# A change to a kernel

A Trainium2 kernel in raw Bass. Each change is traced through the code before it is run; then its result is given, and at the end why.

## The inputs

From the reference program:

~~~python
D_MODEL = 1024
BATCH = 1
SEQ = 256
DEPTH = 2
DEC_BATCH = 8
DEC_SEQ = 4
PAST_LEN = 2048
PAGE_SIZE = 128
CHUNK = 128
A_GROUPS = 8
A_GROUP_DIM = 128
D_A = A_GROUPS * A_GROUP_DIM
D_B = D_MODEL
CONV_W = 31
N_MEM = 256
M_HEADS = 4
M_HEAD_DIM = 256
D_M = M_HEADS * M_HEAD_DIM
PEER_HEADS = 8
PEER_KEY_DIM = 128
PEER_HALF = PEER_KEY_DIM // 2
N_KEYS = 128
N_EXPERTS = N_KEYS * N_KEYS
PEER_TOPK = 16
PEER_BLOCK = 256
EPS = 1e-6
SPLITS = [D_A, 2 * D_A, 2 * D_A + D_B, 2 * D_A + 2 * D_B, 2 * D_A + 2 * D_B + D_M,
          2 * D_A + 2 * D_B + D_M + D_MODEL, 2 * D_A + 2 * D_B + D_M + 2 * D_MODEL]
D_IN = 2 * D_A + 2 * D_B + D_M + 3 * D_MODEL
kernel_name = 'hybrid_sgu_conformer_peer_decoder_step'
_drawn_inputs = setup_inputs
def setup_inputs(seed: int = 0) -> dict:
    key = jax.random.key(seed)
    ks = iter(jax.random.split(key, 40))
    f32 = jnp.float32
    def nrm(shape, scale):
        return jax.random.normal(next(ks), shape, f32) * scale
    def gain(shape):
        return 1.0 + 0.05 * jax.random.normal(next(ks), shape, f32)
    return {
        'x_prompt': nrm((BATCH, SEQ, D_MODEL), 1.0),
        'x_sample': nrm((DEC_BATCH, DEC_SEQ, D_MODEL), 1.0),
        'mem_prompt': nrm((BATCH, N_MEM, D_MODEL), 1.0),
        'cache_mem_k': nrm((DEPTH, DEC_BATCH, N_MEM, M_HEADS, M_HEAD_DIM), 1.0),
        'cache_mem_v': nrm((DEPTH, DEC_BATCH, N_MEM, M_HEADS, M_HEAD_DIM), 1.0),
        'state_conv': nrm((DEPTH, DEC_BATCH, CONV_W - 1, D_B), 0.5),
        'norm_mix_g': gain((DEPTH, D_MODEL)),
        'w_in': nrm((DEPTH, D_MODEL, D_IN), D_MODEL ** -0.5),
        'a_ln_g': gain((DEPTH, D_A)),
        'a_ln_b': nrm((DEPTH, D_A), 0.02),
        'a_ws': nrm((DEPTH, A_GROUPS, CHUNK, CHUNK), 0.5 * CHUNK ** -0.5),
        'a_bs': gain((DEPTH, A_GROUPS, CHUNK)),
        'b_conv_w': nrm((DEPTH, CONV_W, D_B), CONV_W ** -0.5),
        'b_conv_b': nrm((DEPTH, D_B), 0.02),
        'b_ln_g': gain((DEPTH, D_B)),
        'b_ln_b': nrm((DEPTH, D_B), 0.02),
        'mem_norm_g': gain((DEPTH, D_MODEL)),
        'w_mem_k': nrm((DEPTH, D_MODEL, D_M), D_MODEL ** -0.5),
        'w_mem_v': nrm((DEPTH, D_MODEL, D_M), D_MODEL ** -0.5),
        'w_o_a': nrm((DEPTH, D_A, D_MODEL), D_A ** -0.5),
        'w_o_b': nrm((DEPTH, D_B, D_MODEL), D_B ** -0.5),
        'w_o_m': nrm((DEPTH, D_M, D_MODEL), D_M ** -0.5),
        'w_out': nrm((DEPTH, D_MODEL, D_MODEL), 0.5 * D_MODEL ** -0.5),
        'norm_ffn_g': gain((DEPTH, D_MODEL)),
        'peer_wq': nrm((DEPTH, D_MODEL, PEER_HEADS * PEER_KEY_DIM), D_MODEL ** -0.5),
        'peer_keys': nrm((DEPTH, PEER_HEADS, 2, N_KEYS, PEER_HALF), PEER_HALF ** -0.5),
        'peer_u': nrm((DEPTH, N_EXPERTS, D_MODEL), D_MODEL ** -0.5),
        'peer_v': nrm((DEPTH, N_EXPERTS, D_MODEL), (PEER_HEADS * PEER_TOPK) ** -0.5),
        'final_norm_g': gain((D_MODEL,)),
    }
def setup_inputs(seed=0):
    import zlib
    import numpy as np
    out = dict(_drawn_inputs(seed))
    spreads = {}
    factors = {'a_ln_b': 2.787,
     'a_bs': 4.172,
     'b_conv_b': 4.812,
     'b_ln_g': 3.731,
     'b_ln_b': 8.0,
     'norm_ffn_g': 3.812}
    for name, (base, spread) in spreads.items():
        noise = np.random.default_rng([zlib.crc32(name.encode()), seed]).standard_normal(out[name].shape)
        drawn = base * np.exp(spread * noise) if base else spread * noise
        out[name] = __import__('jax').numpy.asarray(drawn.astype(out[name].dtype))
    for name, factor in factors.items():
        out[name] = (out[name] * factor).astype(out[name].dtype)
    return out
~~~

## The kernel

This version passes the check below. Parts that the changes do not touch are left out, as marked.

~~~python
from contextlib import ExitStack
import numpy as np
import concourse.bass as bass
from concourse import mybir
F32 = mybir.dt.float32
U32 = mybir.dt.uint32
ALU = mybir.AluOpType
ACT = mybir.ActivationFunctionType
AX = mybir.AxisListType
P = 128
DEPTH = 2
D = 1024
KB = D // P
# ... lines 14 to 16 left out
CONV_W = 31
# ... lines 18 to 21 left out
PH, NK, TOPK = 8, 128, 16
NEXP = NK * NK
NEG = -3.0e38
PORTIONS = 2 * DEPTH
COLS = (P, P + T_S)
TB = ((0,), (1, 2))
GROUPS = (4, 5)
STEPS = (8, 10)
FIRST = [sum(STEPS[i % 2] for i in range(m)) for m in range(PORTIONS + 1)]
NSTEP = FIRST[PORTIONS]
PAIRS = 8
SLOTS = 5
SCORE_SLOTS = 10
GROUP = []
# ... lines 36 to 59 left out
PER = dict(
# ... lines 61 to 68 left out
    conv=(1, 1), pe_csum=(1, 1), cd=(1, 1), csq=(1, 1), pe_csq=(1, 1), cvar=(1, 1), rt_c=(1, 1), cn=(1, 1), yb=(8, 8),
    pe_mg=(24, 0), pe_proj=(0, 24), gsig=(6, 24), mg=(6, 24), pe_mt=(2, 0), mt=(2, 0), pe_out=(4, 4), xo=(4, 4),
# ... lines 71 to 79 stand in the diff
               "ua": ("pe_ua", i + 1), "out": ("pe_out", i + 1), "wq": ("pe_wq", i + 1)}[kind]
    return name, at(name, m, k)
# ... lines 82 to 118 left out
PLACE = []
# ... lines 120 to 141 left out
    place = PLACE[m % 2]
# ... lines 143 to 153 left out
def build(nc, x_in, consts_in, mem_in, cache_in, state_in, w_in, small_in, vecs_in, fing_in, ws_in, wss_in,
          keys_in, uv_in, y_out, memk_out, memv_out, convp_out, convs_out, vn_out):
    with ExitStack() as ctx:
        def sb(name, shape, dt=F32):
            return ctx.enter_context(nc.sbuf_tensor(name, shape, dt))
        def sem(name):
            return ctx.enter_context(nc.semaphore(name))
        S = {name: sem("s_" + name) for name in tuple(PER) + RUN}
        w_landed = [sem(f"w_landed{i}") for i in range(RING)]
        uv_landed = [sem(f"uv_landed{i}") for i in range(SLOTS)]
# ... lines 164 to 169 stand in the diff
        k_stored, v_stored, k_landed, v_landed = sem("k_stored"), sem("v_stored"), sem("k_landed"), sem("v_landed")
        fing_landed, y_rows = sem("fing_landed"), sem("y_rows")
        spread_landed = sem("spread_landed")
        conv_stored, vn_stored, y_stored = sem("conv_stored"), sem("vn_stored"), sem("y_stored")
        sq_y, ms_y, rt_y, one_set = sem("sq_y"), sem("ms_y"), sem("rt_y"), sem("one_set")
        pe_last, u_landed = sem("pe_last"), sem("u_landed")
        uv_region = sb("uv", [P, 2 * SLOTS * 2 * D])
        uvbuf = [uv_region[:, 2 * D * i:2 * D * (i + 1)] for i in range(2 * SLOTS)]
        ring_region = sb("ring", [P, RING * 2 * D])
        ring = [ring_region[:, 2 * D * i:2 * D * (i + 1)] for i in range(RING)]
        kept_region = sb("kept", [P, len(KEPT) * 2 * D])
        kept = [kept_region[:, 2 * D * i:2 * D * (i + 1)] for i in range(len(KEPT))]
        keys_buf = sb("keys", [P, D])
        x = sb("x", [P, TILES, D])
        consts = sb("consts", [P, 2 * P + 32 + 16])
# ... lines 185 to 196 stand in the diff
        merged_flat = merged[:, :, :].rearrange("p c t -> p (c t)")
        prob = [merged_flat[:, M * i:M * (i + 1)] for i in range(2)]
        probT = [merged_flat[:, M * (2 + i):M * (3 + i)] for i in range(2)]
        osel = merged_flat[:, 4 * M:5 * M]
        merged_rows = merged_flat[:, 0:D]
# ... lines 202 to 226 left out
        pqT = phase[:, 0:KB * COLS[1]].rearrange("p (c t) -> p c t", c=KB)
        xnf_s = phase[0:T_S, KB * COLS[1]:KB * COLS[1] + D]
        fing = phase[:, 0:D]
        xnf_p = sb("xnf", [P, D])
        xnf = [xnf_p[:, :], xnf_s]
        scores = sb("scores", [P, SCORE_SLOTS, 256])
        pick = sb("pick", [P, 512 + 244])
        cand, rest, onehot = pick[:, 0:256], pick[:, 256:512], pick[:, 0:512]
# ... lines 235 to 238 left out
        top_v, top_if, cand_v, ab_f = cut(32), cut(32), cut(16), cut(32)
        pick_k = ab_f
        eid_f, gexp, gate, hid, gel = cut(16), cut(16), cut(32), cut(32), cut(32)
# ... lines 242 to 248 stand in the diff
        bnst = stat[:, 26:38]
        one, root_one = stat[:, 50:51], stat[:, 51:52]
# ... lines 251 to 256 left out
        ids = idx_u[:, 0:32]
        top_i = idx_u[:, 32:64]
        cand_i = idx_u[:, 64:80]
# ... lines 260 to 265 stand in the diff
        ROWS = (P, T_S)
        def landed(m, kind, i):
            if (m, kind, i) in EARLY:
                return early_landed[i], 16
            if (kind, i) in KEPT:
                return kept_landed[KEPT.index((kind, i))], 16 * (m // 2 + 1)
            if kind == "keys":
                return keys_landed, 16 * (m // 2 + 1)
            n = ITEM[m, kind, i]
            return w_landed[n % RING], 16 * (n // RING + 1)
        def dense(m, name):
            return turn[TURN[m % 2][name][0] % 3]
        def two(out, n):
            return out[:, :].rearrange("p (b c) -> p b c", b=2)[:, :, 0:n]
        def buf(m, kind, i):
            if (m, kind, i) in EARLY:
                return uvbuf[6 + i]
            if (kind, i) in KEPT:
                return kept[KEPT.index((kind, i))]
            return ring[ITEM[m, kind, i] % RING]
        @block.sync
        def _(sp):
            def load(m, kind, i):
# ... lines 289 to 291 left out
                if kind == "keys":
                    if m % 2 == 0:
                        if m:
                            sp.wait_ge(S["pe_sc"], at("pe_sc", m, 0))
                        sp.dma_start(keys_buf[:, :], keys_in[P * l:P * (l + 1), :]).then_inc(keys_landed, 16)
# ... lines 297 to 318 left out
            for m in range(PORTIONS):
                l, p = m // 2, m % 2
                rows_l = slice(P * l, P * (l + 1))
                if p == 0:
                    if m:
                        sp.wait_ge(S["yb"], at("yb", m, 0))
                        sp.wait_ge(S["pe_sgu"], at("pe_sgu", m, 0))
                        sp.wait_ge(S["pe_ffn"], at("pe_ffn", m, 0))
                    sp.dma_start(small[:, :], small_in[rows_l, :]).then_inc(small_landed, 16)
                    sp.dma_start(vecs[:, :], vecs_in[rows_l, :]).then_inc(small_landed, 16)
                for n, it in enumerate(items(m)):
# ... lines 330 to 339 left out
                    if p == 1 and n == 8:
                        sp.wait_ge(S["pe_xt"], at("pe_xt", m, 3))
                        sp.wait_ge(S["pe_sc"], at("pe_sc", m, 0))
# ... lines 343 to 356 left out
                        sp.dma_start(memv_out[rows_l, :], phase[:, 2 * D:4 * D]).then_inc(v_stored, 16)
                    if m == 0 and (kind, i) == ("mv", 0):
# ... lines 359 to 364 stand in the diff
                    if p == 0 and (kind, i) == ("out", 0):
                        sp.wait_ge(S["pe_sgu"], at("pe_sgu", m + 1, 0))
                        sp.dma_start(phase[:, 2 * D:4 * D], memv_out[rows_l, :]).then_inc(v_landed, 16)
                    if (kind, i) == (("mg", 2), ("ck", 5))[p]:
# ... lines 369 to 376 left out
            sp.wait_ge(S["pe_sc"], at("pe_sc", PORTIONS, 0))
# ... lines 378 to 392 left out
        @block.gpsimd
# ... lines 394 to 400 stand in the diff
                    pool.wait_ge(S["pe_glu"], at("pe_glu", 1, 4 * (t - 2)))
                if t >= SLOTS:
                    pool.wait_ge(S["v_used"], t - SLOTS + 1)
                if t == PAIRS * NSTEP - 1:
# ... lines 405 to 417 left out
            def mixing(m):
# ... lines 419 to 430 left out
                if p:
# ... lines 432 to 437 left out
                    nc.gpsimd.tensor_copy(seqz_own, yMA[:, :, P:P + T_S].rearrange("p b (n t) -> p n b t", n=NSEQ)).then_inc(S["qz"], 1)
# ... lines 439 to 459 left out
        def _(act):
            def A(out, in_, func, name, bias=0.0, scale=1.0, accum=None):
                ins = nc.scalar.activation(out, in_, func, bias=bias, scale=scale, **({} if accum is None else {"accum_out": accum}))
                return ins.then_inc(S[name], 1)
# ... lines 464 to 476 left out
            def mixing(m):
                l, p = m // 2, m % 2
                place, nt, tiles = PLACE[p], COLS[p], TB[p]
# ... lines 480 to 509 left out
                def weigh(h):
# ... lines 511 to 513 left out
                    A(prob[h % 2], s_bank[h % 2][:, 0:M], ACT.Exp, "pexp", bias=nmax[:, h % 2:h % 2 + 1], scale=HD ** -0.5,
                      accum=rsum[:, h % 2:h % 2 + 1])
# ... lines 516 to 538 left out
                def weigh_sample(j):
# ... lines 540 to 542 left out
                    A(prob[j], s_bank[j][:, 0:M], ACT.Exp, "pexp_s", bias=nmax[:, j:j + 1], scale=HD ** -0.5,
                      accum=rsum[:, j:j + 1])
# ... lines 545 to 657 left out
                if p == 0:
# ... lines 659 to 671 left out
                    for i in range(2):
                        yield place[f"mt{i}"]
                        act.wait_ge(S["pe_mt"], at("pe_mt", m, i + 1))
# ... lines 675 to 688 left out
                for i, t in enumerate(tiles):
                    r = ROWS[i]
                    act.wait_ge(S["xo"], at("xo", m, 4))
                    A(xnf[i], x[0:r, t], ACT.Square, "sq_f", accum=ssq[0:r, t:t + 1])
                for i, t in enumerate(tiles):
                    r = ROWS[i]
# ... lines 695 to 701 stand in the diff
                    act.wait_ge(S["pe_xt2"], at("pe_xt2", m, 3))
                    A(xnT[:, :, P:P + T_S], turn[2][:, 0:256].rearrange("p (k t) -> p k t", k=8), ACT.Copy, "xnt2")
                def score(k):
                    yield place[f"sc{k}"]
                    n = FIRST[m] + k
# ... lines 707 to 728 stand in the diff
                m, t, _, r0 = GROUP[gg]
                if i == 0:
                    act.wait_ge(S["xfrow"], at("xfrow", m + 1, 0))
                    if gg == 1:
                        act.wait_ge(S["pe_xt"], at("pe_xt", 1, 3))
                    if gg >= 2:
                        act.wait_ge(S["dots"], 2 * PAIRS * (gg - 1))
                ins = nc.scalar.activation(xrep[gg % 2][32 * i:32 * (i + 1), :], xnf[1 if t == 2 else 0][r0:r0 + 32], ACT.Copy)
                if i == 3:
# ... lines 738 to 744 stand in the diff
                act.wait_ge(S["scaled"], 2 * s + k // 4 + 1)
                if t >= 4:
# ... lines 747 to 752 left out
            def final(t, rows, groups):
                act.wait_ge(S["pe_sc"], at("pe_sc", PORTIONS, 0))
# ... lines 755 to 794 left out
        def _(dve):
# ... lines 796 to 810 left out
            def mixing(m):
                l, p = m // 2, m % 2
                place, nt, tiles = PLACE[p], COLS[p], TB[p]
# ... lines 814 to 993 left out
                            V.scalar_tensor_tensor(out=out, in0=gate_c, scalar=1.0, in1=own, op0=ALU.add, op1=ALU.mult).then_inc(S["mg"], 1)
# ... lines 995 to 997 left out
                            V.tensor_tensor(out, out, gate_c, ALU.add).then_inc(S["mg"], 1)
                def halves(row, n):
                    return row[:, 512 * n:512 * (n + 1)]
# ... lines 1001 to 1007 left out
                        V.scalar_tensor_tensor(out=out, in0=gate_j, scalar=1.0, in1=own, op0=ALU.add, op1=ALU.mult).then_inc(S["mg"], 1)
# ... lines 1009 to 1011 left out
                        V.tensor_tensor(out, out, gate_j, ALU.add).then_inc(S["mg"], 1)
# ... lines 1013 to 1061 left out
                def norm_c():
# ... lines 1063 to 1067 left out
                    dve.drain()
                    V.tensor_tensor(yB[:, :, 0:nt], yB[:, :, 0:nt], rb[:, 0:nt].unsqueeze(1).to_broadcast([P, KB, nt]), ALU.mult).then_inc(S["cn"], 1)
                if p == 0:
# ... lines 1071 to 1076 left out
                    if m == 0:
                        dve.drain()
# ... lines 1079 to 1103 left out
                for i in range(4):
                    yield place[f"out{i}"]
                    dve.wait_ge(S["pe_out"], at("pe_out", m, i + 1))
                    xs, got = x[:, p, 256 * i:256 * (i + 1)], dense(m, f"out{i}")
                    ins = V.scalar_tensor_tensor(out=xs, in0=got[:, 0:256], scalar=0.5, in1=xs, op0=ALU.mult, op1=ALU.add)
                    if p:
                        for g in range(4):
                            xs = x[0:T_S, 2, 256 * i + 64 * g:256 * i + 64 * (g + 1)]
# ... lines 1112 to 1122 stand in the diff
                    V.reciprocal(rstd[0:r, t:t + 1], rt[0:r, t:t + 1])
# ... lines 1124 to 1130 stand in the diff
            def top16(vals, idx, src, scratch):
                V.max(vals[:, 0:8], src)
                dve.drain()
                V.max_index(idx[:, 0:8], vals[:, 0:8], src)
                V.match_replace(scratch, vals[:, 0:8], src, NEG)
                dve.drain()
                V.max(vals[:, 8:16], scratch)
# ... lines 1138 to 1158 stand in the diff
                dve.drain()
                V.tensor_copy(ab_f, ab_u)
                dve.drain()
                oh3 = onehot.rearrange("p (k a) -> p k a", a=16)
                V.tensor_tensor(oh3, ab_f.unsqueeze(2).to_broadcast([P, 32, 16]),
                                iota16.unsqueeze(1).to_broadcast([P, 32, 16]), ALU.is_equal)
                dve.drain()
                for half in range(2):
                    part = oh3[:, 16 * half:16 * half + 16]
                    V.tensor_tensor(part, part, top_if[:, 16 * half:16 * half + 16].unsqueeze(1).to_broadcast([P, 16, 16]), ALU.mult)
                dve.drain()
                V.tensor_reduce(pick_k, oh3, AX.X, ALU.add)
                dve.drain()
                V.scalar_tensor_tensor(out=eid_f, in0=pick_k[:, 0:16], scalar=float(NK), in1=pick_k[:, 16:32], op0=ALU.mult, op1=ALU.add)
                dve.drain()
                if s == NSTEP - 1:
                    for half in range(2):
                        V.tensor_scalar(ids_last[:, 2 * half:2 * half + 2], eid_f[:, 14:16], 2.0, float(2 * NEXP * l + half), ALU.mult, ALU.add)
                V.tensor_scalar(ids[:, 16 * (s % 2):16 * (s % 2) + 16], eid_f, float(NEXP * l), None, ALU.add).then_inc(S["ids"], 1)
            def gates(s):
                dve.wait_ge(S["gexp"], s + 1)
                V.reciprocal(grec, gsum)
                dve.drain()
                V.tensor_scalar(gate[:, 16 * (s % 2):16 * (s % 2) + 16], gexp, grec, None, ALU.mult)
                dve.drain()
# ... lines 1184 to 1204 left out
            def add_group(gg):
                m, t, _, r0 = GROUP[gg]
                dve.wait_ge(S["v_used"], 2 * PAIRS * (gg + 1))
                for i in range(2):
                    if i:
                        dve.drain()
# ... lines 1211 to 1214 left out
            def final(t, rows, j):
                dve.wait_ge(sq_y, j + 1)
                V.tensor_scalar(msq[rows, t:t + 1], ssq[rows, t:t + 1], 1.0 / D, EPS, ALU.mult, ALU.add).then_inc(ms_y, 1)
                dve.wait_ge(rt_y, j + 1)
                V.reciprocal(rstd[rows, t:t + 1], rt[rows, t:t + 1])
                dve.drain()
                dve.wait_ge(fing_landed, 16)
                for n in range(2):
                    cols = slice(512 * n, 512 * (n + 1))
# ... lines 1224 to 1226 left out
            def last_rows():
                for q in range(4):
                    rows, cols = slice(32 * q, 32 * (q + 1)), slice(256 * q, 256 * (q + 1))
# ... lines 1230 to 1232 left out
                dve.drain()
            def last_norm():
                gg = len(GROUP) - 1
                dve.wait_ge(S["v_used"], 2 * PAIRS * (gg + 1))
                V.tensor_tensor(x_last, x_last, vbank[gg % 2][:, 0:256], ALU.add).then_inc(S["xadd"], 1)
                dve.wait_ge(pe_last, 1)
                V.tensor_scalar(msq_last, s_bank[0][:, 0:1], 1.0 / D, EPS, ALU.mult, ALU.add).then_inc(ms_y, 1)
                dve.wait_ge(rt_y, 4)
                V.reciprocal(rstd_last, rt_last)
                dve.drain()
                V.scalar_tensor_tensor(out=y_last, in0=x_last, scalar=rstd_last, in1=fing_last, op0=ALU.mult, op1=ALU.mult).then_inc(y_rows, 1)
            def layer(s):
                return next(i for i in range(PORTIONS) if s < FIRST[i + 1]) // 2
            V.memset(one, 1.0).then_inc(one_set, 1)
            dve.wait_ge(consts_landed, 16)
# ... lines 1248 to 1255 stand in the diff
            pick_half(1, 1)
            gates(0)
            scale_fold(0, 0)
            scale_fold(0, 1)
            for m in range(PORTIONS):
                mix = first if m == 0 else stepper(mixing(m + 1)) if m + 1 < PORTIONS else None
                for u in range(PAIRS * STEPS[m % 2]):
                    t = PAIRS * FIRST[m] + u
# ... lines 1264 to 1270 stand in the diff
                        gates(s + 1)
                    elif k == 5 and s + 1 < NSTEP:
                        scale_fold(s + 1, 0)
                    elif k == 6 and s + 2 < NSTEP:
# ... lines 1275 to 1294 left out
        def _(pe):
            MM = nc.tensor.matmul
            def weights(m, kind, i):
                pe.wait_ge(*landed(m, kind, i))
                return buf(m, kind, i).rearrange("p (k c) -> p k c", k=KB)
            def down(out, w, b, rhs):
                for k in range(KB):
                    ins = MM(out, w[:, k, P * b:P * (b + 1)], rhs(k), start=k == 0, stop=k == KB - 1)
                return ins
# ... lines 1304 to 1312 left out
            def transposes(rows, rows_s, name, m, ready):
                p = m % 2
                for i in range(2):
                    pe.wait_ge(S[ready], at(ready, m, 1 + i if ready == "xfrow" else 1))
                    for k in range(4):
                        ins = nc.tensor.transpose(turn[i][:, P * k:P * (k + 1)], rows[:, P * (4 * i + k):P * (4 * i + k + 1)], ident)
                    ins.then_inc(S[name], 1)
                if p:
                    pe.wait_ge(S[ready], at(ready, m, PER[ready][1]))
                    for k in range(KB):
                        ins = nc.tensor.transpose(turn[2][:, T_S * k:T_S * (k + 1)], rows_s[:, P * k:P * (k + 1)], ident[0:T_S, 0:T_S])
                    ins.then_inc(S[name], 1)
            def mixing(m):
                l, p = m // 2, m % 2
                place, nt, tiles = PLACE[p], COLS[p], TB[p]
                def tokens(k):
                    return xnT[:, k, 0:nt]
# ... lines 1330 to 1340 left out
                def bank_for(name):
                    if TURN[p][name][1]:
                        of, k = emptied(m, name)
                        pe.wait_ge(S[of], k)
                    return dense(m, name)
# ... lines 1346 to 1537 left out
                def spread(rows, name):
                    for n in range(2):
                        for g in range(4):
                            k = rows.start + 4 * n + g
                            ins = MM(s_bank[n][:, P * g:P * (g + 1)], ident[rows, k:k + 1].to_broadcast([KB, P]), vecs[rows, :],
                                     start=True, stop=True)
                    ins.then_inc(S[name], 1)
# ... lines 1545 to 1587 left out
                def sum_squares():
                    yield place["csq"]
                    if m == 0:
                        pe.wait_ge(S["cred"], 2)
                        ins = MM(t_bank[:, 0:nt], ones, rb[:, 0:nt], start=True, stop=True)
                    else:
                        pe.wait_ge(S["csq"], at("csq", m, 1))
# ... lines 1595 to 1600 stand in the diff
                    pe.wait_ge(S["o"], at("o", m, 4))
                    own_chunk(0, yMA)
# ... lines 1603 to 1627 left out
                    pe.wait_ge(S["yb"], at("yb", m, 8))
# ... lines 1629 to 1641 stand in the diff
                    yield place["ot"]
                    pe.wait_ge(S["osel"], at("osel", m, 1))
# ... lines 1644 to 1681 left out
                    gate(17)
                    pe.wait_ge(S["yb"], at("yb", m, 8))
# ... lines 1684 to 1690 stand in the diff
                        if i == 0:
                            pe.wait_ge(S["mg"], at("mg", m, 24))
                        across(out[:, 0:256], lambda k: merged[:, k, 0:P], w)
                        ins = across_sample(out, lambda k: merged[:, k, P:nt], w)
                    else:
                        for k in range(KB):
                            if i == 0 and k % 4 == 0:
# ... lines 1698 to 1708 stand in the diff
                        pe.wait_ge(*landed(m, "keys", 0))
# ... lines 1710 to 1725 stand in the diff
                    if i == 3:
                        pe.wait_ge(S["pq"], at("pq", m, 1))
                    w = weights(m, "wq", i)
                    for b in range(2):
                        ins = down(turn[i % 3][:, 256 * b:256 * b + nt], w, b, tokens)
                    ins.then_inc(S["pe_wq"], 1)
                    if i == 1:
                        yield from score(0)
                if m == 0:
                    pe.wait_ge(S["pq"], at("pq", m, 4))
# ... lines 1736 to 1771 left out
            MM(s_bank[0][:, 0:1], fold_last, ssq_last, start=True, stop=True).then_inc(pe_last, 1)
def kernel(**inputs):
    import concourse.bacc as bacc
    from concourse.bass_utils import run_bass_kernel_spmd
    I = {k: np.asarray(v) for k, v in inputs.items()}
    L = DEPTH
    def cols(w):
        return w.reshape(KB, P, -1).transpose(1, 0, 2)
# ... lines 1780 to 1789 left out
    for l in range(L):
        w = cols(I["w_in"][l])
        part = [w[:, :, D * i:D * (i + 1)] for i in range(8)]
        def blocks(a, b):
            return [np.concatenate([a[:, :, P * c:P * (c + 1)], b[:, :, P * c:P * (c + 1)]], axis=2) for c in range(KB)]
        def quarters(a):
            return [a[:, :, 256 * i:256 * (i + 1)] for i in range(4)]
        tiles = blocks(part[3], part[2])
# ... lines 1798 to 1801 left out
        for i, (g, name) in enumerate(((part[7], "w_o_m"), (part[5], "w_o_a"), (part[6], "w_o_b"))):
            for first, a in ((GATE, g), (OWN, cols(I[name][l]))):
                for n in range(2):
# ... lines 1805 to 1817 stand in the diff
    ws = I["a_ws"].transpose(0, 3, 1, 2)
# ... lines 1819 to 1825 stand in the diff
        "vecs_in": vecs.reshape(L * P, P), "fing_in": fing, "ws_in": ws.reshape(L * P, -1),
        "wss_in": wss.reshape(L * T_S, -1), "keys_in": keys.reshape(L * P, -1),
        "uv_in": np.concatenate([I["peer_u"], I["peer_v"]], axis=2).reshape(-1, 2 * D),
# ... lines 1829 to 1847 left out
    return tuple(np.ascontiguousarray(a) for a in (y_prompt, y_sample, mk, mvv, cp, cs, vn))
~~~

## The check

Each version is built for the chip and then run in the instruction-level simulator with its race detector on. The run must end, and the outputs must be finite and agree with the reference within bounds. A version can fail by a data race, a semaphore race, a deadlock, NaN or inf, wrong values, a read of memory that it has not written, or a refusal by the build. The simulator fills memory that was never written with NaN and refuses most reads of bytes that still belong to an earlier tile.

## Change 1, to the kernel above

~~~diff
--- before.py
+++ after.py
@@ -71,9 +71,10 @@
     memred=(1, 0), cred=(2, 0), pe_ffn=(1, 1), sq_f=(1, 2), ms_f=(1, 2), rt_f=(1, 2), xfrow=(2, 3), pe_xt2=(2, 3), xnt2=(2, 3),
     pe_wq=(4, 4), pq=(4, 4), pe_sc=STEPS, score=STEPS,
 )
+PER_0 = dict(pe_ffn=0, pe_xt2=4, xnt2=4)
 RUN = ("ids", "cmax", "gexp", "scaled", "dots", "gel", "diag", "v_used", "xrep", "xadd")
 def at(name, m, k):
-    return sum(PER[name][i % 2] for i in range(m)) + k
+    return sum(PER_0.get(name, PER[name][0]) if i == 0 else PER[name][i % 2] for i in range(m)) + k
 def freed(m, kind, i):
     name, k = {"glu": ("pe_glu", 2 * i + 2), "mk": ("pe_mk", i + 1), "mv": ("pe_mv", i + 1), "q": ("pe_q", i + 1),
                "ck": ("pe_sk", i + 1), "va": ("pe_va", i + 1), "cv": ("pe_so", i + 1), "mg": (("pe_mg", "pe_proj")[m % 2], i + 1),
@@ -164,6 +165,8 @@
         x_landed = [sem(f"x_landed{t}") for t in range(TILES)]
         early_landed = [sem(f"early_landed{i}") for i in range(len(EARLY))]
         kept_landed = [sem(f"kept_landed{i}") for i in range(len(KEPT))]
+        row_landed, half_scored, half_out = sem("row_landed"), sem("half_scored"), sem("half_out")
+        ids_first, pe_rms, rms_out = sem("ids_first"), sem("pe_rms"), sem("rms_out")
         keys_landed = sem("keys_landed")
         consts_landed, small_landed = sem("consts_landed"), sem("small_landed")
         mem_landed, state_landed, ws_landed = sem("mem_landed"), sem("state_landed"), sem("ws_landed")
@@ -185,12 +188,13 @@
         ident, ones = consts[:, 0:P], consts[:, P:2 * P]
         fold = consts[:, 2 * P:2 * P + 32]
         iota16 = consts[:, 2 * P + 32:2 * P + 48]
-        small = sb("small", [P, KB * CONV_W + 5 * KB])
+        small = sb("small", [P, KB * CONV_W + 6 * KB])
         wconv = small[:, 0:KB * CONV_W].rearrange("p (c w) -> p c w", c=KB)
-        g_mix, g_mem, conv_b, bln_g, bln_b = (small[:, KB * (CONV_W + i):KB * (CONV_W + i + 1)] for i in range(5))
+        g_mix, g_mem, conv_b, bln_g, bln_b, g_ffn = (small[:, KB * (CONV_W + i):KB * (CONV_W + i + 1)] for i in range(6))
         vecs = sb("vecs", [P, P])
         BS, LN_G, LN_B, FFN_G = (slice(32 * i, 32 * i + KB) for i in range(4))
         ln_rows = [uvbuf[i][:, 0:D] for i in range(2)]
+        ffn_row = uvbuf[2][:, 0:D]
         def feature(name):
             return sb(name, [P, KB, COLS[1]])
         xnT, yMA, yB, merged = feature("xnT"), feature("yMA"), feature("yB"), feature("merged")
@@ -242,7 +246,9 @@
         gsum, grec, ncmax = cut(1), cut(1), cut(1)
         diag = sb("diag", [P, 4, 2, 32])
         gated_fold = sb("gated_fold", [P, 2 * PAIRS, 32])
+        cand2 = gated_fold[:, 0:PAIRS].rearrange("p c t -> p (c t)")
         stat = sb("stat", [P, 60])
+        rms_step = stat[:, 56:60]
         ssq, msq, rt, rstd = (stat[:, 3 * i:3 * i + 3] for i in range(4))
         rsum, rmax, nmax, rinv = (stat[:, 12 + 2 * i:14 + 2 * i] for i in range(4))
         mv = stat[:, 20:26].rearrange("p (t c) -> p t c", t=3)
@@ -260,6 +266,7 @@
         ab_u = idx_u[:, 80:112]
         bank = [ctx.enter_context(nc.psum_tensor(f"bank{i}", [P, 512], F32)) for i in range(8)]
         vbank, turn, s_bank, t_bank = bank[0:2], bank[2:5], bank[5:7], bank[7]
+        quarter_bank = (vbank[0], vbank[1], t_bank, s_bank[1])
         def score_bank(m, k):
             return (t_bank, turn[1] if m else vbank[1]) if k % 2 else s_bank
         block = ctx.enter_context(nc.Block())
@@ -359,6 +366,7 @@
                         for i, rows in enumerate((LN_G, LN_B)):
                             sp.dma_start(ln_rows[i], vecs_in[rows, :].rearrange("k c -> (k c)").unsqueeze(0).to_broadcast([P, D])).then_inc(
                                 spread_landed, 16)
+                        sp.dma_start(ffn_row, vecs_in[FFN_G, :].rearrange("k c -> (k c)").unsqueeze(0).to_broadcast([P, D])).then_inc(row_landed, 16)
                         for _, _, c in EARLY:
                             r = WROW["glu", c]
                             sp.dma_start(uvbuf[6 + c], w_in[P * r:P * (r + 1), :]).then_inc(early_landed[c], 16)
@@ -394,7 +402,10 @@
         def _(pool):
             def gather(t):
                 s, k, b = t // PAIRS, t % PAIRS, t % SLOTS
-                pool.wait_ge(S["ids"], s + 1)
+                if t < PAIRS // 2:
+                    pool.wait_ge(ids_first, 1)
+                else:
+                    pool.wait_ge(S["ids"], s + 1)
                 if t == 2:
                     pool.wait_ge(S["pe_xt"], at("pe_xt", 1, 3))
                 if t in (3, 4):
@@ -695,7 +706,7 @@
                     act.wait_ge(S["ms_f"], at("ms_f", m, i + 1))
                     A(rt[0:r, t:t + 1], msq[0:r, t:t + 1], ACT.Sqrt, "rt_f")
                 yield place["tr2"]
-                for i in range(2):
+                for i in range(2 if m else 0):
                     act.wait_ge(S["pe_xt2"], at("pe_xt2", m, i + 1))
                     A(xnT[:, 4 * i:4 * i + 4, 0:P], turn[i][:, :].rearrange("p (k t) -> p k t", k=4), ACT.Copy, "xnt2")
                 if p:
@@ -707,22 +718,25 @@
                     act.wait_ge(S["pe_sc"], at("pe_sc", m, k + 1))
                     if n >= SCORE_SLOTS:
                         act.wait_ge(S["cmax"], n - SCORE_SLOTS + 1)
-                    for b in range(2):
+                    for b in (0, 1) if n else (1,):
                         ins = nc.scalar.activation(scores[:, n % SCORE_SLOTS, NK * b:NK * (b + 1)], score_bank(m, k)[b][:, 0:NK], ACT.Copy)
                     ins.then_inc(S["score"], 1)
                 for i in range(4):
                     yield place[f"wq{i}"]
-                    if m == 0 and i == 0:
-                        repeat_rows(0, 0)
-                        repeat_rows(0, 1)
                     act.wait_ge(S["pe_wq"], at("pe_wq", m, i + 1))
                     A(pqT[:, 2 * i:2 * i + 2, 0:nt], two(turn[i % 3], nt), ACT.Copy, "pq")
                     if m == 0 and i == 0:
-                        repeat_rows(0, 2)
+                        act.wait_ge(half_scored, 1)
+                        nc.scalar.activation(scores[:, 0, 0:NK], score_bank(0, 0)[0][:, 0:NK], ACT.Copy).then_inc(half_out, 1)
                     if i == 1:
                         yield from score(0)
                     if m == 0 and i == 1:
-                        repeat_rows(0, 3)
+                        act.wait_ge(pe_rms, 1)
+                        nc.scalar.activation(rms_step, vbank[0][:, 0:4], ACT.Copy).then_inc(rms_out, 1)
+                        repeat_rows(0, 0)
+                        repeat_rows(0, 1)
+                    if m == 0 and i >= 2:
+                        repeat_rows(0, i)
                 for k in range(1, STEPS[p]):
                     yield from score(k)
             def repeat_rows(gg, i):
@@ -738,7 +752,7 @@
                     ins.then_inc(S["xrep"], 1)
             def gate_exp(s):
                 act.wait_ge(S["cmax"], s + 1)
-                A(gexp, cand_v, ACT.Exp, "gexp", bias=ncmax, accum=gsum)
+                A(gexp, cand_v, ACT.Exp, "gexp", bias=ncmax, scale=1.0 if s >= FIRST[1] else rms_step[:, s // 2:s // 2 + 1], accum=gsum)
             def diags(t):
                 s, k = t // PAIRS, t % PAIRS
                 act.wait_ge(S["gel"], t + 1)
@@ -1112,11 +1126,18 @@
                             ins = V.scalar_tensor_tensor(out=xs, in0=got[32 * g:32 * (g + 1), 256:320], scalar=0.5, in1=xs,
                                                          op0=ALU.mult, op1=ALU.add)
                     ins.then_inc(S["xo"], 1)
+                    for n in {2: (0, 1), 3: (2, 3)}.get(i, ()) if m == 0 else ():
+                        dve.wait_ge(S["pe_xt2"], n + 1)
+                        V.tensor_tensor(xnT[:, 2 * n:2 * n + 2, 0:P], quarter_bank[n][:, 0:256].rearrange("p (k t) -> p k t", k=2),
+                                        g_ffn[:, 2 * n:2 * n + 2].unsqueeze(2).to_broadcast([P, 2, P]), ALU.mult).then_inc(S["xnt2"], 1)
                 for i, t in enumerate(tiles):
                     r = ROWS[i]
                     dve.wait_ge(S["sq_f"], at("sq_f", m, i + 1))
                     V.tensor_scalar(msq[0:r, t:t + 1], ssq[0:r, t:t + 1], 1.0 / D, EPS, ALU.mult, ALU.add).then_inc(S["ms_f"], 1)
-                dve.wait_ge(S["pe_ffn"], at("pe_ffn", m, 1))
+                if m:
+                    dve.wait_ge(S["pe_ffn"], at("pe_ffn", m, 1))
+                else:
+                    dve.wait_ge(row_landed, 16)
                 for i, t in enumerate(tiles):
                     r = ROWS[i]
                     dve.wait_ge(S["rt_f"], at("rt_f", m, i + 1))
@@ -1124,7 +1145,7 @@
                     dve.drain()
                     for n in range(2):
                         ins = V.scalar_tensor_tensor(out=halves(xnf[i], n), in0=halves(x[0:r, t], n), scalar=rstd[0:r, t:t + 1],
-                                                     in1=s_bank[n][0:r, :], op0=ALU.mult, op1=ALU.mult)
+                                                     in1=s_bank[n][0:r, :] if m else halves(ffn_row, n), op0=ALU.mult, op1=ALU.mult)
                         if i == 0 or n == 1:
                             ins.then_inc(S["xfrow"], 1)
                 yield place["end"]
@@ -1138,21 +1159,70 @@
                 dve.drain()
                 V.max_index(idx[:, 8:16], vals[:, 8:16], scratch)
             def pick_half(s, half):
-                if half == 0:
+                if s == 0 and half == 0:
+                    dve.wait_ge(half_out, 1)
+                elif s == 0 or half == 0:
                     m = next(i for i in range(PORTIONS) if s < FIRST[i + 1])
                     dve.wait_ge(S["score"], at("score", m, s - FIRST[m] + 1))
                     dve.drain()
                 top16(top_v[:, 16 * half:16 * half + 16], top_i[:, 16 * half:16 * half + 16],
                       scores[:, s % SCORE_SLOTS, NK * half:NK * (half + 1)], rest[:, NK * half:NK * (half + 1)])
-            def pick_pairs():
+            def sum_pairs():
                 dve.drain()
                 V.tensor_tensor(cand.rearrange("p (a b) -> p a b", a=16), top_v[:, 0:16].unsqueeze(2).to_broadcast([P, 16, 16]),
                                 top_v[:, 16:32].unsqueeze(1).to_broadcast([P, 16, 16]), ALU.add)
                 V.tensor_copy(top_if, top_i)
                 dve.drain()
+            def shift(s):
+                if s >= FIRST[1]:
+                    V.tensor_scalar(ncmax, cand_v[:, 0:1], -1.0, None, ALU.mult).then_inc(S["cmax"], 1)
+                    return
+                if s == 0:
+                    dve.wait_ge(rms_out, 1)
+                V.tensor_scalar(ncmax, cand_v[:, 0:1], rms_step[:, s // 2:s // 2 + 1], -1.0, ALU.mult, ALU.mult).then_inc(S["cmax"], 1)
+            def pick_pairs(s):
+                sum_pairs()
                 top16(cand_v, cand_i, cand, rest)
                 dve.drain()
-                V.tensor_scalar(ncmax, cand_v[:, 0:1], -1.0, None, ALU.mult).then_inc(S["cmax"], 1)
+                shift(s)
+            def experts(s, l, a, b):
+                n = b - a
+                V.tensor_scalar(ab_u[:, a:b], cand_i[:, a:b], 4, None, ALU.logical_shift_right)
+                V.tensor_scalar(ab_u[:, 16 + a:16 + b], cand_i[:, a:b], 15, None, ALU.bitwise_and)
+                dve.drain()
+                pick2, ab2 = (v.rearrange("p (h k) -> p h k", h=2)[:, :, a:b] for v in (ab_f, ab_u))
+                V.tensor_copy(pick2, ab2)
+                dve.drain()
+                oh = onehot.rearrange("p (h k a) -> p h k a", h=2, a=16)
+                for half in range(2):
+                    c = 16 * half
+                    V.tensor_tensor(oh[:, half, a:b], ab_f[:, c + a:c + b].unsqueeze(2).to_broadcast([P, n, 16]),
+                                    iota16.unsqueeze(1).to_broadcast([P, n, 16]), ALU.is_equal)
+                dve.drain()
+                for half in range(2):
+                    part = oh[:, half, a:b]
+                    V.tensor_tensor(part, part, top_if[:, 16 * half:16 * half + 16].unsqueeze(1).to_broadcast([P, n, 16]), ALU.mult)
+                dve.drain()
+                for half in range(2):
+                    V.tensor_reduce(pick_k[:, 16 * half + a:16 * half + b], oh[:, half, a:b], AX.X, ALU.add)
+                dve.drain()
+                V.scalar_tensor_tensor(out=eid_f[:, a:b], in0=pick_k[:, a:b], scalar=float(NK), in1=pick_k[:, 16 + a:16 + b], op0=ALU.mult, op1=ALU.add)
+                dve.drain()
+                return V.tensor_scalar(ids[:, 16 * (s % 2) + a:16 * (s % 2) + b], eid_f[:, a:b], float(NEXP * l), None, ALU.add)
+            def pick_first():
+                sum_pairs()
+                V.max(cand_v[:, 0:8], cand)
+                dve.drain()
+                V.max_index(cand_i[:, 0:8], cand_v[:, 0:8], cand)
+                V.match_replace(cand2, cand_v[:, 0:8], cand, NEG)
+                dve.drain()
+                experts(0, 0, 0, 8).then_inc(ids_first, 1)
+                V.max(cand_v[:, 8:16], cand2)
+                dve.drain()
+                V.max_index(cand_i[:, 8:16], cand_v[:, 8:16], cand2)
+                dve.drain()
+                experts(0, 0, 8, 16).then_inc(S["ids"], 1)
+                shift(0)
             def pick_experts(s, l):
                 V.tensor_scalar(ab_u[:, 0:16], cand_i, 4, None, ALU.logical_shift_right)
                 V.tensor_scalar(ab_u[:, 16:32], cand_i, 15, None, ALU.bitwise_and)
@@ -1248,8 +1318,7 @@
             stepper(mixing(0))(1e9)
             pick_half(0, 0)
             pick_half(0, 1)
-            pick_pairs()
-            pick_experts(0, 0)
+            pick_first()
             first = stepper(mixing(1))
             first(PLACE[1]["tr"])
             pick_half(1, 0)
@@ -1264,7 +1333,7 @@
                     s, k = t // PAIRS, t % PAIRS
                     dots(t)
                     if k == 0 and s + 1 < NSTEP:
-                        pick_pairs()
+                        pick_pairs(s + 1)
                     elif k == 1 and s + 1 < NSTEP:
                         pick_experts(s + 1, layer(s + 1))
                     elif k == 3 and s + 1 < NSTEP:
@@ -1595,6 +1664,71 @@
                         for k in range(KB):
                             ins = MM(t_bank[:, 0:nt], ones, csq[p][:, k, 0:nt], start=k == 0, stop=k == KB - 1)
                     ins.then_inc(S["pe_csq"], 1)
+                def merge_turn(i):
+                    out = bank_for(f"mt{i}")
+                    pe.wait_ge(S["mg"], at("mg", m, 5 + i))
+                    for k in range(4):
+                        ins = nc.tensor.transpose(out[:, P * k:P * (k + 1)], merged_rows[:, P * (4 * i + k):P * (4 * i + k + 1)], ident)
+                    ins.then_inc(S["pe_mt"], 1)
+                def first_out(i, r):
+                    out, w = dense(0, f"out{i}"), buf(0, "out", i).rearrange("p (k c) -> p k c", k=KB)
+                    pe.wait_ge(S["mt"], 1 + r)
+                    for k in range(4 * r, 4 * r + 4):
+                        ins = MM(out[:, 0:256], yMA[:, k, 0:P], w[:, k, :], start=k == 0, stop=k == KB - 1)
+                    return ins
+                def turn_quarter(i):
+                    pe.wait_ge(S["xo"], i + 1)
+                    for k in (2 * i, 2 * i + 1):
+                        ins = nc.tensor.transpose(quarter_bank[i][:, P * (k % 2):P * (k % 2 + 1)], x[:, 0, P * k:P * (k + 1)], ident)
+                    ins.then_inc(S["pe_xt2"], 1)
+                def first_tail():
+                    merge_turn(0)
+                    for i in range(2):
+                        pe.wait_ge(*landed(0, "out", i))
+                        bank_for(f"out{i}")
+                        first_out(i, 0)
+                    merge_turn(1)
+                    for i in range(2):
+                        first_out(i, 1).then_inc(S["pe_out"], 1)
+                    for i in (2, 3):
+                        w, out = weights(0, "out", i), bank_for(f"out{i}")
+                        for k in range(KB):
+                            ins = MM(out[:, 0:256], yMA[:, k, 0:P], w[:, k, :], start=k == 0, stop=k == KB - 1)
+                        ins.then_inc(S["pe_out"], 1)
+                        if i == 2:
+                            turn_quarter(0)
+                            turn_quarter(1)
+                    turn_quarter(2)
+                    w = weights(0, "wq", 0)
+                    for k in range(KB):
+                        if k == 3:
+                            turn_quarter(3)
+                        if k % 2 == 0:
+                            pe.wait_ge(S["xnt2"], k // 2 + 1)
+                        MM(turn[0][:, 0:P], w[:, k, 0:P], tokens(k), start=k == 0, stop=k == KB - 1)
+                    down(turn[0][:, 256:256 + P], w, 1, tokens).then_inc(S["pe_wq"], 1)
+                    w = weights(0, "wq", 1)
+                    down(turn[1][:, 0:P], w, 0, tokens)
+                    pe.wait_ge(*landed(0, "keys", 0))
+                    pe.wait_ge(S["pq"], 1)
+                    half_score(0, 0, 0).then_inc(half_scored, 1)
+                    down(turn[1][:, 256:256 + P], w, 1, tokens).then_inc(S["pe_wq"], 1)
+                    pe.wait_ge(S["pq"], 2)
+                    half_score(0, 0, 1).then_inc(S["pe_sc"], 1)
+                    pe.wait_ge(S["xfrow"], 1)
+                    for j in range(4):
+                        for i in range(4):
+                            ins = MM(vbank[0][32 * i:32 * (i + 1), j:j + 1], ident[:, 32 * j:32 * (j + 1)], rstd[:, 0:1], start=True, stop=True)
+                    ins.then_inc(pe_rms, 1)
+                def half_score(m, k, b):
+                    keys = keys_buf[:, :].rearrange("p (h b n) -> p h b n", h=PH // 2, b=2)
+                    a = GROUP[(FIRST[m] + k) // 2][2]
+                    for i in range(4):
+                        h = 4 * (k % 2) + i
+                        part = slice(64 * (h % 2), 64 * (h % 2 + 1))
+                        ins = MM(score_bank(m, k)[b][32 * i:32 * (i + 1), 0:NK], pqT[part, 4 * (k % 2) + 2 * b + i // 2, a:a + 32],
+                                 keys[part, h // 2, b], start=True, stop=True)
+                    return ins
                 if p == 0:
                     yield from gate_chunk(0)
                     yield place["pr0"]
@@ -1629,13 +1763,9 @@
                     own_chunk(4, yB)
                     yield place["pr5"]
                     own_chunk(5, yB)
-                    for i in range(2):
+                    for i in range(2 if m else 0):
                         yield place[f"mt{i}"]
-                        out = bank_for(f"mt{i}")
-                        pe.wait_ge(S["mg"], at("mg", m, 5 + i))
-                        for k in range(4):
-                            ins = nc.tensor.transpose(out[:, P * k:P * (k + 1)], merged_rows[:, P * (4 * i + k):P * (4 * i + k + 1)], ident)
-                        ins.then_inc(S["pe_mt"], 1)
+                        merge_turn(i)
                 else:
                     yield place["mg0"]
                     gate(0)
@@ -1684,7 +1814,10 @@
                     project(16, yB)
                     project(17, yB)
                     yield from gated(18, 24, yB)
-                for i in range(4):
+                if m == 0:
+                    yield place["out0"]
+                    first_tail()
+                for i in range(4 if m else 0):
                     yield place[f"out{i}"]
                     w, out = weights(m, "out", i), bank_for(f"out{i}")
                     if p:
@@ -1698,11 +1831,12 @@
                                 pe.wait_ge(S["mt"], at("mt", m, 1 + k // 4))
                             ins = MM(out[:, 0:256], yMA[:, k, 0:P], w[:, k, :], start=k == 0, stop=k == KB - 1)
                     ins.then_inc(S["pe_out"], 1)
-                yield place["ffn"]
-                spread(FFN_G, "pe_ffn")
-                yield place["tr2"]
-                pe.wait_ge(S["xo"], at("xo", m, 4))
-                transposes(xnf[0], xnf[1], "pe_xt2", m, "xfrow")
+                if m:
+                    yield place["ffn"]
+                    spread(FFN_G, "pe_ffn")
+                    yield place["tr2"]
+                    pe.wait_ge(S["xo"], at("xo", m, 4))
+                    transposes(xnf[0], xnf[1], "pe_xt2", m, "xfrow")
                 def score(k):
                     yield place[f"sc{k}"]
                     if k == 0:
@@ -1710,16 +1844,9 @@
                     pe.wait_ge(S["pq"], at("pq", m, 2 if k == 0 else 4))
                     if k >= 2:
                         pe.wait_ge(S["score"], at("score", m, k - 1))
-                    keys = keys_buf[:, :].rearrange("p (h n) -> p h n", h=PH)
-                    a = GROUP[(FIRST[m] + k) // 2][2]
-                    for i in range(4):
-                        h = 4 * (k % 2) + i
-                        for b in range(2):
-                            part = slice(64 * b, 64 * (b + 1))
-                            ins = MM(score_bank(m, k)[b][32 * i:32 * (i + 1), 0:NK], pqT[part, h, a:a + 32], keys[part, h],
-                                     start=True, stop=True)
-                    ins.then_inc(S["pe_sc"], 1)
-                for i in range(4):
+                    half_score(m, k, 0)
+                    half_score(m, k, 1).then_inc(S["pe_sc"], 1)
+                for i in range(0 if m else 2, 4):
                     yield place[f"wq{i}"]
                     if i == 0:
                         pe.wait_ge(S["xnt2"], at("xnt2", m, 2 + p))
@@ -1805,13 +1932,14 @@
                     for r in range(2):
                         wide[first[2 * i + n] + r] = a[:, 4 * r:4 * r + 4, 512 * n:512 * (n + 1)].reshape(P, KB, 256)
         tiles += [wide[i] for i in range(24)]
-        tiles += quarters(cols(I["w_out"][l])) + quarters(cols(I["peer_wq"][l]))
+        halves = I["peer_wq"][l].reshape(D, 2, PH // 2, 2, 64).transpose(0, 1, 3, 2, 4).reshape(D, D)
+        tiles += quarters(cols(I["w_out"][l])) + quarters(cols(halves))
         wl.append(np.stack(tiles))
     wall = np.stack(wl)
     def chan(a):
         return a.reshape(L, KB, P).transpose(0, 2, 1)
     wc = I["b_conv_w"].reshape(L, CONV_W, KB, P).transpose(0, 3, 2, 1).reshape(L, P, -1)
-    small = np.concatenate([wc] + [chan(I[n]) for n in ("norm_mix_g", "mem_norm_g", "b_conv_b", "b_ln_g", "b_ln_b")], axis=2)
+    small = np.concatenate([wc] + [chan(I[n]) for n in ("norm_mix_g", "mem_norm_g", "b_conv_b", "b_ln_g", "b_ln_b", "norm_ffn_g")], axis=2)
     vecs = np.stack([I["a_bs"], *(I[n].reshape(L, KB, P) for n in ("a_ln_g", "a_ln_b", "norm_ffn_g"))], axis=1)
     vecs = np.concatenate([vecs, np.zeros((L, 4, 32 - KB, P), vecs.dtype)], axis=2)
     fing = np.broadcast_to(I["final_norm_g"][None], (P, D))
@@ -1819,7 +1947,7 @@
     wss = np.zeros((L, NSEQ, DSEQ, KB, NSEQ, DSEQ), ws.dtype)
     for n in range(NSEQ):
         wss[:, n, :, :, n, :] = ws[:, :DSEQ, :, :DSEQ]
-    keys = I["peer_keys"].transpose(0, 2, 4, 1, 3)
+    keys = I["peer_keys"].reshape(L, PH // 2, 2, 2, NK, 64).transpose(0, 2, 5, 1, 3, 4)
     arrays = {
         "x_in": x_rows.reshape(P, TILES, D), "consts_in": consts, "mem_in": memT, "cache_in": cache.reshape(-1, 2 * D),
         "state_in": state.reshape(L * P, -1), "w_in": wall.reshape(L * NW * P, -1), "small_in": small.reshape(L * P, -1),
~~~

### Trace

**Step 1. Hunks in order.**
- `PER_0`/`at`: portion 0 now counts pe_ffn 0, pe_xt2 4, xnt2 4.
- Six semaphores: row_landed, half_scored, half_out, ids_first, pe_rms, rms_out.
- `small` grows by KB columns (g_ffn); `ffn_row` = uvbuf[2][:, 0:D]; `cand2` = gated_fold[:, 0:8]; `rms_step` = stat[:, 56:60]; `quarter_bank` = vbank[0], vbank[1], t_bank, s_bank[1].
- sync: one ffn_row load. gpsimd: t < 4 waits ids_first.
- ACT: no xnt2 copies in portion 0; score step 0 split in halves; rms copy; repeat_rows moved; exp scale per step.
- DVE: xnT written by quarters; ffn_row replaces s_bank as gain; `pick_first`, `experts`, `shift`.
- PE: `first_tail`, `half_score`; ffn spread and transposes skipped for m == 0.
- Host: wq columns and keys permuted; norm_ffn_g added to small.

**Step 2. Counts.** Portion 0 signals pe_xt2 in turn_quarter(0..3): 4. DVE signals xnt2 for n = 0..3: 4. pe_ffn: no spread, 0. For m = 1, `at("pe_xt2", 1, 1)` = 5, the next increment. The sync wait `at("pe_ffn", 2, 0)` = 0 + 1, met by portion 1's spread. These agree.

**Step 3. Host layout.** `reshape(D, 2, 4, 2, 64).transpose(0, 1, 3, 2, 4)` puts head 4kk+i, half b at block 4kk + 2b + i//2, partition 64(i%2). `half_score` reads `pqT[part, 4 * (k % 2) + 2 * b + i // 2]` with part from h%2 = i%2. Keys become (h%2, 64) on partitions and (h//2, b, n) on the free axis, read as `keys[part, h // 2, b]`. Each head keeps its values. Half b=0 of step 0 needs blocks 0 and 1, written by wq0 (pq 1); b=1 needs blocks 2 and 3 (pq 2). The waits match.

**Step 4. Row tiles in one bank.** Before, one bank saw one row half; now i = 0..3 alternate partitions 0-63 and 64-127 into one bank. The PSUM page of the Trainium skill warns, quoting the vendor, that different row tiles may not access the same bank at once, while its measured collision is per bank × quadrant. The outputs here are `[32*i:32*(i+1)]`, four different quadrants, so the measured condition is avoided, though the vendor's wider wording leaves some risk on a chip.

**Step 5. Does first_tail deadlock?** PE: mt0 transposes after mg 5; first halves of out0 and out1 wait mt 1, which ACT gives after pe_mt 1; mt1; then pe_out 1 and 2. out2 gives pe_out 3; quarters 0 and 1 wait xo 1 and 2, which need pe_out 1 and 2. DVE at i=2 gives xo 3, then waits pe_xt2 1 and 2, already on their way. out3 gives pe_out 4 and quarter 2 waits xo 3. wq0: k=0 waits xnt2 1, k=2 waits 2, k=3 runs quarter 3 (xo 4), k=4 waits 3, k=6 waits 4. DVE at i=3 signals xo 4 before waiting pe_xt2 3 and 4. No cycle appears.

**Step 6. Turn banks.** Could the half-finished out0 and out1 share a bank with mt1? If the rotation lists mt0, mt1, out0, out1 in sequence, they take b, b+1, b+2, b, and out1's reuse of mt0's bank is covered by its mt 1 wait. wq0 writes turn[0] once xnt2 ≥ 1, which follows only xo 3, so out3 may still be unread by DVE. This is harmful only if out3 sits in turn[0]. The TURN table is left out, so the collision cannot be established. turn[1] is written after k=6's xnt2 4 wait, hence after xo 4, and turn[2] later still.

**Step 7. quarter_bank.** t_bank held the convolution sums, whose results feed cn, yb, mg, mt and so out; xo 3 is far downstream. s_bank[1] held attention scores or spread rows, also upstream of the merge. Each quarter's DVE read signals xnt2; half_score(0,0,1) into s_bank[1] follows xnt2 4. Step 1's t_bank and vbank[1] are also behind xnt2 4. half_score(0,0,0) writes s_bank[0] while ACT later reads it and PE writes s_bank[1]: different banks.

**Step 8. The rms path.** `ident[:, 32j:32j+32]` times rstd[:,0:1] gives out[r] = rstd[32j+r], copied to quadrant i. Steps 2j and 2j+1 use tokens 32j.., so index s//2 (0..3 for s < 8) is right. PE waits xfrow 1, which follows the reciprocal and its drain. vbank[0] was last read for xnt2 1. Does a later PE write into vbank[0] overtake ACT's copy? Its diags need scaled, which need gates, gexp, cmax, and `shift(0)` waits rms_out; ordered. Positive scaling leaves top-16 order alone; exp(rstd·c − rstd·max) restores the normalised gate. xnf, used by dots, is still fully normalised.

**Step 9. ACT order.** pq 1, half_scored, half_out; pq 2, pe_sc 1, score; pe_rms, rms_out; repeat_rows 0 and 1, then 2 and 3 at wq2 and wq3. PE issues half_score 0 before finishing wq1, so ACT's wait on half_scored precedes nothing PE needs beyond pq 1. pe_rms waits xfrow 1, produced after ACT's earlier Sqrt. All four repeats remain; xfrow `at(1,0)` = 2 is met.

**Step 10. pick_first.** `experts(0,0,0,8)` writes onehot columns 0:128 and 256:384, over cand and rest. cand's readers, max_index and match_replace, are followed by a drain; the remaining candidates sit in cand2, outside pick. The second call writes 128:256 and 384:512. ab_f aliases pick_k, but the compare is drained before tensor_reduce writes it. The `onehot` and `ab_f` slices read in each call were written by that call. `cand2` is 8·32 = 256 wide, as cand.

**Step 11. Gather.** Eight pairs split 16 experts; pairs 0..3 use columns 0..7 if two columns go to each pair in order (the gather body is left out). ids_first is signalled by the write of those columns; t = 4 waits ids 1. t = 1 overwrites uvbuf[2], 3: ffn_row's last read precedes ids_first through DVE drains. The load lands before `row_landed` 16 is passed, broadcast from rows 96..103 of layer 0.

**Step 12. g_ffn, operands and space.** `chan` puts channel 128k+p at [p, k], matching xnT. The reload at m = 2 waits yb of portion 1, downstream of DVE's quarter writes. A PSUM and an SBUF input to tensor_tensor is one PSUM input, allowed. Scalar pointer plus immediate, and a pointer scale with pointer bias on ACT, are legal. Growth is 32 bytes per partition. stat[:, 56:60] may be named in left-out lines, but no printed name overlaps it.

**Step 13. Weighing.** No printed line fails. The riskiest new access is wq0's early write into turn[0] before xo 4, decided by an unseen bank table; next is PE's rms write into vbank[0], closed by `dve.wait_ge(rms_out, 1)` in `shift`. The forecast is that the version passes, with a PSUM data race as the main alternative.

Verdict before the run: it passes the check (chance of passing: 72 in 100).

### Result

The version passed the check. It also gave the right result on a Trainium2 chip.

## Why change 1 passed

A near version failed with a data race:

~~~text
PsumBankConflict: PSUM bank conflict (core 0): DVE READ(bank0) and the earlier PE WRITE(bank0) both use PSUM bank 0, partitions 0-31, and nothing orders them: the earlier instruction is PE instruction #607 and engine DVE is only synchronized with PE instructions through #605.
Prior Instruction I-12244 :  PE Matmult out=[dt.float32@bank0_set+384:[[512, 128], [1, 128]]] in=[dt.float32@consts_set:[[304, 128], [1, 128]], dt.float32@x_set+384:[[3072, 128], [1, 128]]] start_tensor_calc=True stop_tensor_calc=True is_transpose=True tile_size=(128, 128) tile_position=(0, 0)  update:S[s_pe_xt2]++1
[cut]
~~~

From that version to this one:

~~~diff
--- before.py
+++ after.py
@@ -267,4 +267,5 @@
         bank = [ctx.enter_context(nc.psum_tensor(f"bank{i}", [P, 512], F32)) for i in range(8)]
         vbank, turn, s_bank, t_bank = bank[0:2], bank[2:5], bank[5:7], bank[7]
+        quarter_bank = (vbank[0], vbank[1], t_bank, s_bank[1])
         def score_bank(m, k):
             return (t_bank, turn[1] if m else vbank[1]) if k % 2 else s_bank
@@ -1128,5 +1129,5 @@
                     for n in {2: (0, 1), 3: (2, 3)}.get(i, ()) if m == 0 else ():
                         dve.wait_ge(S["pe_xt2"], n + 1)
-                        V.tensor_tensor(xnT[:, 2 * n:2 * n + 2, 0:P], vbank[n // 2][:, 256 * (n % 2):256 * (n % 2) + 256].rearrange("p (k t) -> p k t", k=2),
+                        V.tensor_tensor(xnT[:, 2 * n:2 * n + 2, 0:P], quarter_bank[n][:, 0:256].rearrange("p (k t) -> p k t", k=2),
                                         g_ffn[:, 2 * n:2 * n + 2].unsqueeze(2).to_broadcast([P, 2, P]), ALU.mult).then_inc(S["xnt2"], 1)
                 for i, t in enumerate(tiles):
@@ -1679,5 +1680,5 @@
                     pe.wait_ge(S["xo"], i + 1)
                     for k in (2 * i, 2 * i + 1):
-                        ins = nc.tensor.transpose(vbank[k // 4][:, P * (k % 4):P * (k % 4 + 1)], x[:, 0, P * k:P * (k + 1)], ident)
+                        ins = nc.tensor.transpose(quarter_bank[i][:, P * (k % 2):P * (k % 2 + 1)], x[:, 0, P * k:P * (k + 1)], ident)
                     ins.then_inc(S["pe_xt2"], 1)
                 def first_tail():
~~~

The easiest place to break is the overlap of DVE's quarter reads with PE's next transposes. After quarter 0, `dve.wait_ge(S["pe_xt2"], n + 1)` lets DVE read while PE is still doing `turn_quarter(1)`; nothing makes PE wait. What keeps it right is `quarter_bank = (vbank[0], vbank[1], t_bank, s_bank[1])`: four quarters in four banks, so the unordered write and read never share one.

The near version used `vbank[k // 4]`, putting quarters 0 and 1 both in bank 0, at columns 0-255 and 256-511. Its message fits exactly. The PE write at `bank0_set+384` is k = 3, the last transpose of quarter 1, with `update:S[s_pe_xt2]++1`. DVE is synchronized through #605, likely the end of quarter 0, and the write is #607. Columns are disjoint, but the rule in the Trainium skill's PSUM page goes by bank and 32-partition quadrant; the message applies it to bank 0, partitions 0-31. Quarters 2 and 3 shared `vbank[1]` in the same way (not run separately). On a chip the page reports `PSUM_COLLISION`; the near version was not run there.

The trace in hindsight. The forecast was right, but no step asked whether PE writes one quarter while DVE reads the one before. Step 7 checked `t_bank` and `s_bank[1]` against their earlier contents, steps 7 and 8 checked the banks against their next users, and step 5 left the loose pairing of `pe_xt2` and `xnt2` at no deadlock. So the decisive protection, one bank per quarter, went unnamed, and step 13 put the risk elsewhere.

Step 6 rested on the left-out `TURN` table; the simulator pass reports no conflict for out3 and `turn[0]`. Step 4's doubt about alternating row halves in one bank is answered for this kernel by the right result on the chip. Step 7 on older bank contents and step 11 on the gather body also rested on left-out lines.

To carry over. When a PE producer is split into pieces so another engine can read each one early, check that the next piece goes to a different PSUM bank or 32-partition quadrant, or waits for the read; disjoint columns in one bank and quadrant do not separate them.
